# A change to a kernel

A Trainium2 kernel in raw Bass. Each change is traced through the code before it is run; then its result is given, and at the end why.

## The inputs

From the reference program:

~~~python
D_MODEL = 1024
BATCH = 1
SEQ = 512
DEPTH = 2
GRID_W = 64
CTX_LEN = 256
HEAD_DIM = 64
N_HEADS_A = 8
N_KV_A = 2
N_HEADS_B = 8
N_KV_B = 2
BRANCH_WIDTH = 512
CONV_K = 3
WINDOW = 128
Q_BLOCK = 128
N_BRANCH = 3
N_EXPERTS = 16
EXPERT_HIDDEN = 1024
CAPACITY_FACTOR = 2
ROPE_BASE = 10000.0
EPS = 1e-6
NEG_INF = -1e30
KV_A = N_KV_A * HEAD_DIM
KV_B = N_KV_B * HEAD_DIM
KV_END = 2 * KV_A + 2 * KV_B
OFF_QA = KV_END
OFF_QB = OFF_QA + N_HEADS_A * HEAD_DIM
OFF_CONV = OFF_QB + N_HEADS_B * HEAD_DIM
OFF_GATE = OFF_CONV + 3 * BRANCH_WIDTH
PROJ_WIDTH = OFF_GATE + N_BRANCH * D_MODEL
DEPTH_2 = 1
A_HEAD_DIM = 64
A_HEADS_PER_GROUP = 4
A_GROUPS = ((128, 1), (512, 4), (2048, 16))
A_HEADS = A_HEADS_PER_GROUP * len(A_GROUPS)
A_WIDTH = A_HEADS * A_HEAD_DIM
A_OUT = A_HEADS_PER_GROUP * A_HEAD_DIM
A_ROT_DIM = A_HEAD_DIM // 4
A_ROPE_THETA = 500000.0
B_HEADS = 8
B_NOPE = 64
B_ROPE = 32
B_QK = B_NOPE + B_ROPE
B_V = 64
B_Q_RANK = 512
B_KV_RANK = 256
B_ROPE_THETA = 10000.0
def setup_inputs(seed=0):
    out = dict(first_inputs(seed))
    for name, value in second_inputs(seed + 1).items():
        if name != "x":
            out[name + "_2"] = value
    return out
def setup_inputs(seed=0):
    import zlib
    import numpy as np
    out = dict(_drawn_inputs(seed))
    spreads = {}
    factors = {'g_mix': 3.532,
     'g_ffn': 4.627,
     'qg_a': 8.0,
     'kg_a': 8.0,
     'qg_b': 8.0,
     'kg_b': 8.0,
     'sink_b': 8.0,
     'b_gate_2': 64.0,
     'mla_q_norm_2': 22.68,
     'norm_mix_pre_2': 6.072,
     'mla_kv_norm_2': 8.0,
     'w_o_a_2': 3.127,
     'norm_mix_post_2': 8.0,
     'norm_mlp_pre_2': 8.0,
     'norm_mlp_post_2': 21.702}
    for name, (base, spread) in spreads.items():
        noise = np.random.default_rng([zlib.crc32(name.encode()), seed]).standard_normal(out[name].shape)
        drawn = base * np.exp(spread * noise) if base else spread * noise
        out[name] = __import__('jax').numpy.asarray(drawn.astype(out[name].dtype))
    for name, factor in factors.items():
        out[name] = (out[name] * factor).astype(out[name].dtype)
    return out
~~~

## The kernel

This version passes the check below. Parts that the changes do not touch are left out, as marked.

~~~python
from contextlib import ExitStack
import numpy as np
import concourse.bass as bass
from concourse import mybir
F32 = mybir.dt.float32
BF16 = mybir.dt.bfloat16
F32R = mybir.dt.float32r
U32 = mybir.dt.uint32
ALU = mybir.AluOpType
ACT = mybir.ActivationFunctionType
AX = mybir.AxisListType.X
D = 1024
# ... lines 13 to 15 left out
KD = 8
# ... lines 17 to 21 left out
KEPT = 3
def constants():
    f = np.float32
    p = np.arange(128)
    parts = {}
# ... lines 27 to 37 left out
    inv = (f(10000.0) ** (-np.arange(16, dtype=f) / f(16))).astype(f)
    ang = np.concatenate([(t // 64).astype(f)[:, None] * inv, (t % 64).astype(f)[:, None] * inv], 1).astype(f)
    turned = p.reshape(2, 2, 2, 16).transpose(0, 2, 1, 3).reshape(128)
    parts["cos1"], parts["sin1"] = (np.ascontiguousarray(t[turned]) for t in tables(ang, 0, 32, 64, 128))
    inv = (f(500000.0) ** (-(np.arange(8, dtype=f) * f(2.0) / f(16)))).astype(f)
    c2, s2 = tables((t.astype(f)[:, None] * inv).astype(f), 0, 8, 64, 128)
# ... lines 44 to 50 stand in the diff
    mw = near(128, -128, 256)
    i, j = p[:, None], p[None, :]
    m0 = np.concatenate([np.where(np.abs(4 * (i - j) + d) <= 64, 0.0, NEG) for d in range(3, -4, -1)], 1).astype(f)
    m1 = np.where(np.abs(i - j) <= 64, 0.0, NEG).astype(f)
    m2 = np.where((i - j) % 4 == 0, 0.0, NEG).astype(f)
# ... lines 56 to 58 left out
    at, off = {}, 0
    for n, a in parts.items():
        at[n] = (off, a.shape[1])
# ... lines 62 to 71 left out
    def up(self, stage, *name):
        self.n += 1
        assert self.settled or (stage, name) not in self.value
        self.value[stage, name] = self.n
        return self.sem, 1
    def at(self, stage, *name):
        return self.sem, self.value[stage, name] if self.settled else 1
class Banks:
    def __init__(self, tiles):
        self.tiles, self.of, self.held = tiles, {}, {}
# ... lines 82 to 84 left out
    def take(self, key, *freed):
        tile, when = self.queue.pop(0)
        self.queue.append((tile, freed))
        self.of[key] = tile
        return tile, when
    def hold(self, key, *freed):
        tile, when = self.queue.pop(0)
        self.held[key] = (tile, freed)
        self.of[key] = tile
        return tile, when
    def back(self, key):
        self.queue.append(self.held.pop(key))
class Tally:
    def then_inc(self, sem, by):
        return self
    def wait_ge(self, sem, value):
        return self
    def matmul(self, *a, **k):
        return self
    transpose = activation = tensor_tensor = scalar_tensor_tensor = tensor_scalar = matmul
    tensor_copy = tensor_reduce = reciprocal = max = match_replace = memset = dma_start = stream_shuffle = matmul
    max_index = indirect_dma_start = matmul
# ... lines 107 to 109 left out
    def wait_ge(self, sem, value):
        if self.counts.get(id(sem), 0) < value:
            self.counts[id(sem)] = value
            self.e.wait_ge(sem, value)
# ... lines 114 to 125 left out
class SeenVector(Seen):
    def __init__(self, e):
        super().__init__(e)
# ... lines 129 to 135 stand in the diff
        self.pieces, self.units, self.n, self.unit, self.plain, self.heads = [], [], 0, {}, {}, set()
    def split(self, name, cols, *pieces):
        first, size = self.n, 0
        for srcs, many in pieces:
            self.pieces.append(self.slots.add(srcs, many, "split", self.n))
# ... lines 141 to 146 left out
    def raw(self, name, srcs, many, *freed):
        self.plain[name] = len(self.pieces)
        self.pieces.append(self.slots.add(srcs, many, "plain", freed))
class Slots:
    def __init__(self, aps, sems, once=0, first=None):
        self.aps, self.sems, self.count, self.n, self.turn = aps, sems, [0] * len(sems), 0, len(aps) - once
        self.first = first or range(len(aps))
    def add(self, srcs, many, kind, what):
# ... lines 155 to 160 left out
def piece(*srcs):
    k, n, a = srcs[0].shape[0] // 128, srcs[0].shape[1], len(srcs)
    return [(lambda b, i=i: b[:, 0:k * n * a].rearrange("p (k a n) -> p k a n", k=k, a=a)[:, :, i],
             src.rearrange("(k p) n -> p k n", p=128)) for i, src in enumerate(srcs)], k * n * a
# ... lines 165 to 172 left out
def build(nc, I, cst, cmask, crope, at, out):
    ctx = ExitStack()
    with ctx:
# ... lines 176 to 181 left out
        AR = lambda a, n: arena[:, a:a + n]
# ... lines 183 to 186 left out
        tmp = sb("tmp", 5632)
        C = sb("consts", cst.shape[1])
        K = lambda n: C[:, at[n][0]:at[n][0] + at[n][1]]
        MB = sb("maskb", NMASK, BF16)
        ones = sb("ones", 128)
        PT = sb("PT", 256)
        mod = sb("mod", 2 * 96)
# ... lines 194 to 202 left out
        whole = ctx.enter_context(nc.psum_tensor("ps", [128, 4096], F32))
        bank = Banks([whole[:, 1024 * i:1024 * i + 1024] for i in range(4)])
# ... lines 205 to 215 left out
        halves = Slots([ring[:, i * 1024:(i + 1) * 1024] for i in range(2 * KEPT)], s_h)
        SIG = []
        def signals(*names):
            made = [Signal(sem(n)) for n in names]
            SIG.extend(made)
            return made
        p_pt, p_xt, p_mod, p_modt, dn, p_bo, p_n, a_hd, a_sc, a_tr, a_pv, p_br, p_rt, p_xs, e_in, e_tr, e_dn, e_cb, p_out = signals(
            "p_pt", "p_xt", "p_mod", "p_modt", "dn", "p_bo", "p_n", "a_hd", "a_sc", "a_tr", "a_pv", "p_br", "p_rt", "p_xs",
            "e_in", "e_tr", "e_dn", "e_cb", "p_out")
# ... lines 225 to 232 stand in the diff
            pass
        def dense_memory(n):
# ... lines 235 to 285 left out
        ident = K("ident")
        colA = lambda r: PT[:, r:r + 1]
        colB = lambda r: PT[:, 128 + r:129 + r]
# ... lines 289 to 295 stand in the diff
        raw2 = [tmp[:, 2304 + i * 768:3072 + i * 768] for i in range(2)]
        work = [tmp[:, i * 768:(i + 1) * 768] for i in range(5)]
        stat = [sm[:, 8 * i:8 * i + 8] for i in range(8)]
        xload = AR(R1, 6144).rearrange("p (c d) -> p c d", c=6)
        QO = AR(6144, 6144).rearrange("p (c t) -> p c t", c=8)
# ... lines 301 to 314 left out
        L_ = [AR(R2 + 768 * i, 768) for i in range(4)]
        affT = aff[:, 0:96].rearrange("p (t e) -> p t e", t=6)
        TAKE, PICK = aff[:, 96:112].bitcast(U32), aff[:, 112:144]
        BEST, FOUND, INDEX = L_[3][0:48, 0:64], L_[3][0:48, 64:128].bitcast(U32), L_[3][0:48, 128:192]
        wrv = wr[:, 0:256].rearrange("p (l k e) -> p l k e", l=2, k=8)
        def mod_source(m):
# ... lines 321 to 326 stand in the diff
                return piece(wb)
            half = wb.rearrange("(g c p) n -> g p c n", g=2, p=64)
            return [(lambda b, g=g: b[64 * g:64 * g + 64, 0:4 * n].rearrange("p (k n) -> p k n", k=4), half[g])
                    for g in (0, 1)], 4 * n
# ... lines 331 to 341 stand in the diff
            jobs += [(("r", 2 + 4 * a + c), head_halves(w_in, 512 + 512 * a + 64 * c, 256)) for a in (0, 1) for c in range(4)]
            jobs += [(("c", fp, part, f), column(w_in, 1536 + 512 * part + 256 * fp + 128 * f))
                     for fp in (0, 1) for part in (1, 2, 0) for f in (0, 1)]
            X.split(jobs[0][0], 128, jobs[0][1])
# ... lines 346 to 353 stand in the diff
                for d in range(KD):
                    t = 8 * br + d
                    if d % 2 == 0:
                        gate(t + 1)
                    if d % 2:
# ... lines 359 to 365 stand in the diff
        def expert_loads(l):
            found = []
            def add(name, src, *freed):
                srcs = [(lambda b: b, src.rearrange("(p k) n -> p (k n)", k=2)) if l else
                        (lambda b: b.rearrange("p (k n) -> p k n", k=2), src.rearrange("(k p) n -> p k n", p=128))]
# ... lines 371 to 418 left out
        def free_of(X, p):
            kind, what = X.pieces[p][3:5]
# ... lines 421 to 457 left out
        def sp_dense(e, X, before, between=None):
# ... lines 459 to 515 left out
        def pe_aside(e, X, name, what, M, kn, o, last, key, *freed):
# ... lines 517 to 522 left out
            e.wait_ge(*lo.at(X.key, X.units[u][1] - 1))
            for k in range(kn):
                e.wait_ge(*d_xl.at(X.key, what, k))
                for p, (w, h) in enumerate(((wh, m.XH), (wh, m.XL), (wl, m.XH))):
                    for n in (0, 1):
                        i = e.matmul(ps[0:M, 256 * n:256 * n + 256], w[:, k, o:o + M], h[:, 2 * k + n, 512:768],
                                     start=k == 0 and p == 0 and n == 0, stop=k == kn - 1 and p == 2, skip_group_check=True)
            if last:
                i.then_inc(*dn.up(X.key, u))
            else:
# ... lines 533 to 544 stand in the diff
            for g in range(4):
# ... lines 546 to 582 stand in the diff
                    e.wait_ge(*p_n.at(stage, k - 2))
                dst = bufs[k % 2]
# ... lines 585 to 590 left out
            e.activation(seen(dst[:, 0:T]), src, ACT.Square).then_inc(*n_sq.up(stage, k))
# ... lines 592 to 638 left out
        def act_start(e):
# ... lines 640 to 643 left out
            e.dma_start(sink[:, :], I["sink_b"].rearrange("l h -> (l h)").rearrange("(o n) -> o n", o=1).broadcast_to([128, 16])).then_inc(s_sk, 16)
            for l in (0, 1):
                e.dma_start(wrv[:, l], I["w_router"][l].rearrange("(k p) e -> p k e", p=128)).then_inc(s_r, 16)
            e.wait_ge(*d_st.at("st", "PT"))
            e.activation(sm[:, 0:16], PT[:, 128:144], ACT.Sigmoid).then_inc(*c_st.up("st", "sig"))
            for k in range(0, KD, 2):
                e.wait_ge(*p_xt.at("st", k))
                e.activation(XT[:, k, :], bank.of["xt", k][:, 0:T0], ACT.Copy).then_inc(*c_st.up("st", "xt", k))
            e.wait_ge(*c_st.at("st", "xt", 6))
            e.wait_ge(*d_st.at("st", "xt", 7))
            e.wait_ge(*d_st.at("st", "eps"))
# ... lines 655 to 661 stand in the diff
            e.memset(eps[:, :], EPS).then_inc(*d_st.up("st", "eps"))
            e.memset(cs[:, :], 0.0).then_inc(*d_st.up("st", "cs0"))
            e.memset(wr[:, 256:272], 0.0).then_inc(*d_st.up("st", "wr0"))
            e.wait_ge(*p_pt.at("st"))
            e.tensor_copy(PT[:, :], bank.of["pt"][:, 0:256]).then_inc(*d_st.up("st", "PT"))
            e.wait_ge(*c_st.at("st", "sig"))
            e.wait_ge(*d_st.at("st", "cs0"))
            e.tensor_tensor(csv[:, :, 0:2], PT[:, 128:144].rearrange("p (w k) -> p k w", w=2),
                            sm[:, 0:16].rearrange("p (w k) -> p k w", w=2), ALU.mult).then_inc(*d_st.up("st", "cs"))
            for k in range(1, KD, 2):
                e.wait_ge(*p_xt.at("st", k))
                e.tensor_copy(XT[:, k, :], bank.of["xt", k][:, 0:T0]).then_inc(*d_st.up("st", "xt", k))
            e.wait_ge(s_sk, 16)
# ... lines 675 to 681 stand in the diff
            e.wait_ge(s_rows, 16 * len(row_sources))
            e.transpose(ps[:, 0:128], rows[:, 0:128], ident)
            e.transpose(ps[:, 128:256], rows[:, 128:256], ident).then_inc(*p_pt.up("st"))
# ... lines 685 to 692 left out
            e.wait_ge(*d_st.at("st", "cs"))
# ... lines 694 to 696 left out
            for k in range(KD):
                pe_square(e, "n0", k, KD, T0, sqr[k % 2])
                for _ in range(1 + k % 2):
                    m += 1
                    pe_mod(e, m)
# ... lines 702 to 711 stand in the diff
                for w, (a, b) in enumerate(segs(T0)):
                    e.wait_ge(*d_y.at(X.key, k, w))
                    e.activation(m.XH[:, k, a:b], raw2[k % 2][:, a:b], ACT.Identity,
                                 bias=mcol(l, 0, k, w)).then_inc(*c_xh.up(X.key, "mod", k, w))
        def dve_split_mod(e, l, norm):
            m, X = MD[l], WX[l]
            def low(k):
                for w, (a, b) in enumerate(segs(T0)):
                    e.wait_ge(*c_xh.at(X.key, "mod", k, w))
                    e.scalar_tensor_tensor(out=m.XL[:, k, a:b], in0=raw2[k % 2][:, a:b], scalar=mcol(l, 0, k, w),
                                           in1=m.XHf[:, k, a:b], op0=ALU.add, op1=ALU.subtract).then_inc(*d_xl.up(X.key, "mod", k, w))
# ... lines 723 to 761 left out
        def dve_rope(e, stage, n, T, M, sin, dst, lo_, normed, swap=SWAP16):
# ... lines 763 to 770 left out
            e.wait_ge(*d_z.at(stage, n))
            if normed:
                e.tensor_tensor(y[:, 0:NX], y[:, 0:NX], z[:, 0:NX], ALU.add).then_inc(*d_s.up(stage, n))
                e.wait_ge(*d_s.at(stage, n))
                e.wait_ge(*c_ex.at(stage, n))
                e.tensor_tensor(dst, y[:, 0:T], sq[:, 0:T], ALU.mult).then_inc(*d_o.up(stage, n))
            else:
                e.tensor_tensor(dst, y[lo_:M, 0:NX], z[lo_:M, 0:NX], ALU.add).then_inc(*d_o.up(stage, n))
        def pe_proj(e, l):
# ... lines 780 to 795 stand in the diff
            for j, name in enumerate(CONV):
# ... lines 797 to 803 stand in the diff
                act_high(e, X, 0)
            act_split_mod(e, l)
            act_high(e, X, 1)
            e.wait_ge(*dn.at(X.key, X.unit["v"]))
            if l == 0:
                e.wait_ge(*d_st.at("st", "mask"))
            for n in (0, 1):
                c = min(4, 6 - 4 * n)
                src = bank.of[(X.key, "v"), n].rearrange("p (c d) -> p c d", c=4)
                e.activation(VT[:, 4 * n:4 * n + c], src[:, 0:c], ACT.Copy).then_inc(*c_ev.up(X.key, "v", n))
            gains = [colB(96 + l), colB(100 + l)] + [colB(94 + 4 * a + l) for a in (0, 1) for c in range(4)]
            for n in range(10):
                act_high(e, X, X.unit["r", n] + 1)
# ... lines 817 to 824 stand in the diff
            act_rope_norm(e, X.key, 9, rope_T(l, 9))
            T = T0 if l == 0 else NX
            for j, name in enumerate(CONV):
                _, fp, part, f = name
                u = X.unit[name]
                if j:
                    act_high(e, X, u + 1)
                if part == 1:
# ... lines 833 to 840 stand in the diff
        def dve_proj(e, l, norm):
            X = WX[l]
            if l == 0:
                dve_low(e, X, 0)
# ... lines 845 to 856 stand in the diff
            dve_rope(e, X.key, 9, rope_T(l, 9), 128, K("sin1"), dsts[9], 0, True)
            T = T0 if l == 0 else NX
            for j, name in enumerate(CONV):
                _, fp, part, f = name
# ... lines 861 to 866 left out
                if part == 2:
# ... lines 868 to 871 left out
                    e.tensor_scalar(v[:, 0:T], u[:, 0:T], cw(1), None, ALU.mult).then_inc(*d_cv.up(X.key, fp, f, "v1"))
                    e.wait_ge(*d_cv.at(X.key, fp, f, "v1"))
                    for a, b in segs(T):
                        e.scalar_tensor_tensor(out=v[:, a + 1:b], in0=u[:, a:b - 1], scalar=cw(0), in1=v[:, a + 1:b],
                                               op0=ALU.mult, op1=ALU.add).then_inc(*d_cv.up(X.key, fp, f, "v0", a))
                    for a, b in segs(T):
                        e.wait_ge(*d_cv.at(X.key, fp, f, "v0", a))
                        e.scalar_tensor_tensor(out=v[:, a:b - 1], in0=u[:, a + 1:b], scalar=cw(2), in1=v[:, a:b - 1],
                                               op0=ALU.mult, op1=ALU.add).then_inc(*d_cv.up(X.key, fp, f, "v" if b == T else "v2"))
                elif part == 0:
# ... lines 882 to 888 stand in the diff
                self.steps = [(s, g) for g, gr in enumerate(groups) for s in gr["steps"]]
# ... lines 890 to 931 left out
        def act_soft(e, A, i):
# ... lines 933 to 936 left out
            src, dst = A.units(i, A.scores(i)), A.units(i, A.P[i % 3])
# ... lines 938 to 950 left out
        def pe_turn(e, A, i, n):
            src = A.units(i, A.P[i % 3])
# ... lines 953 to 963 left out
        def act_turn(e, A, i):
# ... lines 965 to 967 left out
            dst, src = load_sides(A, i, 0)
            e.wait_ge(*a_tr.at(A.stage, i, 0))
            e.activation(dst, src, ACT.Copy).then_inc(*a_pt.up(A.stage, i))
        def dve_turn(e, A, i):
# ... lines 972 to 974 left out
            for n in range(1, A.last_load(i) + 1):
                dst, src = load_sides(A, i, n)
# ... lines 977 to 980 left out
        def pe_product(e, A, g):
            pv = A.groups[g]["pv"]
# ... lines 983 to 1053 left out
        def both_heads(PT, qs, many):
            PT = PT.rearrange("p (g c) q -> p g c q", g=2)
            return [([(g, b) for g in (0, 1) for b in (2 * n, 2 * n + 1)], PT[:, :, 2 * n:2 * n + 2, qs], 2) for n in range(many // 2)]
        def mixer_attention(l):
            groups = []
            PTB = MG.rearrange("p c t -> p (c t)").rearrange("p (b c q) -> p b c q", b=2, c=12)
            by_head = lambda PT: PT.rearrange("p (g c) q -> p g c q", g=2)
            for br in (0, 1):
                for c in range(4):
# ... lines 1063 to 1068 left out
                    for part in range(2):
                        PT = PTB[:, len(groups) % 2]
                        steps = []
                        for qb in (2 * part, 2 * part + 1):
# ... lines 1073 to 1079 left out
                            j0, o = ((0, 1), (0, 0), (2, 1), (2, 0))[qb]
# ... lines 1081 to 1096 left out
                        if br == 0:
                            turned_to = (range(6), (4, 5, 0, 1, 2, 3))
                            pv = [(x // 2, [(64 * g, val(turned_to[g][x], g), PT[:, 6 * g + x, :], 0, 256) for g in (0, 1)]) for x in range(6)]
                        else:
                            pv = [(1, [(64 * g, val((4, 5, 2 * part, 2 * part + 1)[x], g), PT[:, 6 * g + x, :], 0, 256) for g in (0, 1)]) for x in range(4)]
# ... lines 1102 to 1104 left out
                    if l == 0:
                        PT = PTB[:, len(groups) % 2]
# ... lines 1107 to 1110 left out
                        pv = [(1, [(64 * g, val(4 + x, g), PT[:, 6 * g + x, :], 0, 256) for g in (0, 1)]) for x in (0, 1)]
                        groups.append(dict(steps=[dict(U=4, stride=256, width=256, scale=0.125, sink=both, prods=prods, apart=(None, None), loads=loads)],
                                           pv=pv, out=QO[:, ch_, 512:768]))
# ... lines 1114 to 1155 left out
        def pe_merge(e, l):
            X = WX[l]
            T = T0 if l == 0 else NX
# ... lines 1159 to 1167 stand in the diff
                                pe_branch0(e, br, d, dd, d_wg.at(X.key, t - 1 + dd))
# ... lines 1169 to 1180 stand in the diff
            X = WX[l]
            T = T0 if l == 0 else NX
            for br in range(3):
# ... lines 1184 to 1190 left out
                for d in range(KD):
                    t = 8 * br + d
                    act_high(e, X, X.unit["g", br, d] + 1)
                    e.wait_ge(*dn.at(X.key, X.unit["g", br, d]))
# ... lines 1195 to 1202 stand in the diff
            for d in range(KD):
                e.wait_ge(*(l_ma.at(X.key, 16 + d)))
                e.activation(MD[l].XH[:, d, 0:T], MG[:, d, 0:T], ACT.Copy).then_inc(*c_xh.up(X.key, "out", d))
            for d in range(KD):
                act_high(e, X, X.unit["o", d] + 1)
                if d:
                    e.wait_ge(*d_xo.at(X.key, d - 1))
                    act_square(e, f"f{l}", d - 1, XT[:, d - 1, 0:T], T, sqr, tmp[:, 2304:3072])
            e.wait_ge(*d_xo.at(X.key, KD - 1))
            act_square(e, f"f{l}", KD - 1, XT[:, KD - 1, 0:T], T, sqr, tmp[:, 2304:3072])
            act_rstd(e, f"f{l}", KD, T, D)
        def dve_merge(e, l):
            X = WX[l]
            T = T0 if l == 0 else NX
            def weigh(br, d):
# ... lines 1218 to 1222 left out
                e.tensor_tensor(g if br else MG[:, d, 0:T], g, ps[:, 0:T], ALU.mult).then_inc(*d_wg.up(X.key, t))
            def low(d):
                e.wait_ge(*c_xh.at(X.key, "out", d))
                e.tensor_tensor(MD[l].XL[:, d, 0:T], MG[:, d, 0:T], MD[l].XHf[:, d, 0:T], ALU.subtract).then_inc(*d_xl.up(X.key, "out", d))
            for br in range(3):
# ... lines 1228 to 1230 left out
                    else:
                        dve_branch0(e, br, c)
# ... lines 1233 to 1240 stand in the diff
                                low(k)
# ... lines 1242 to 1252 stand in the diff
                    e.scalar_tensor_tensor(out=XT[:, d, a:b], in0=bank.of[X.key, "o", d][:, a:b], scalar=mcol(l, 2, d, w), in1=XT[:, d, a:b],
                                           op0=ALU.mult, op1=ALU.add).then_inc(*d_xo.up(X.key, *((d,) if b == T else (d, "x"))))
        def pool_merge(e, l):
            X = WX[l]
            T = T0 if l == 0 else NX
            for br in (1, 2):
                for d in range(KD):
                    t = 8 * br + d
                    e.wait_ge(*d_wg.at(X.key, t))
# ... lines 1262 to 1270 left out
        def pe_choice(e, l):
# ... lines 1272 to 1277 left out
            e.wait_ge(*d_st.at("st", "wr0"))
            for k in range(KD):
                e.wait_ge(*r_act.at(st, "h", k))
                for a, b in segs(T):
                    i = e.matmul(ps[32 * (k % 4):32 * (k % 4) + 32, a:b], wr[:, 128 * l + 16 * k:128 * l + 16 * k + 32], HT[:, k, a:b],
                                 start=k < 4, stop=k > 3, skip_group_check=True)
            i.then_inc(*p_rt.up(st, "lgp"))
            ps, when = bank.take((st, "lg"), r_dve.at(st, "af"))
            for w in when:
# ... lines 1287 to 1293 stand in the diff
                e.wait_ge(*w)
            e.wait_ge(*r_dve.at(st, "mu"))
            for a, b, cap, c0, c1 in sides:
                r = 8 * c0
                for c in range(c0, c1):
                    i = e.matmul(ps[r:r + 16, 128 * (c - c0):128 * (c - c0) + 128], affT[:, c, :], ident, start=c == c0, stop=True,
                                 skip_group_check=True)
# ... lines 1301 to 1386 left out
        def dve_choice(e, l):
# ... lines 1388 to 1422 left out
            src = E
            for r in range(8):
# ... lines 1425 to 1434 left out
                src = dst
            e.wait_ge(*r_dve.at(st, "found", 7))
            if l == 0:
                e.tensor_copy(INDEX[0:48, 0:32], FOUND[0:48, 0:32]).then_inc(*r_dve.up(st, "index", "c"))
                e.tensor_copy(INDEX[0:16, 32:64], FOUND[0:16, 32:64]).then_inc(*r_dve.up(st, "index"))
            else:
                e.tensor_copy(INDEX[0:16, :], FOUND[0:16, :]).then_inc(*r_dve.up(st, "index"))
# ... lines 1442 to 1444 left out
                e.tensor_copy(TAKE[0:64, :], ps[0:64, 0:16]).then_inc(*r_dve.up(st, "take", "x"))
                e.tensor_scalar(TAKE[64:96, :], ps[64:96, 512:528], float(NX), None, ALU.add).then_inc(*r_dve.up(st, "take"))
                e.tensor_copy(PICK[:, 16:32], ps[:, 528:544]).then_inc(*r_dve.up(st, "pick", "c"))
            else:
                e.tensor_copy(TAKE[:, 0:8], ps[:, 16:24]).then_inc(*r_dve.up(st, "take"))
            e.tensor_copy(PICK[:, 0:16], ps[:, 16:32]).then_inc(*r_dve.up(st, "pick"))
        MANY = NE // 2
        DONE = [("in", 0), ("in", 1)] + [x for p in range(1, MANY) for x in (("in", 2 * p), ("dn", p - 1), ("in", 2 * p + 1))] + [("dn", MANY - 1)]
# ... lines 1453 to 1462 left out
        def slot_of(l, name):
            s, arrived = arrival[l][name]
            return ES[l].aps[s].rearrange("p (k n) -> p k n", k=2), arrived
        def emptied(e, l, n):
            if n < 0:
                return
            kind, x = DONE[n]
# ... lines 1470 to 1563 left out
        def pe_inner(e, l, x):
# ... lines 1565 to 1570 left out
            for k2 in range(4):
                for w in (0, 1):
                    W, arrived = slot_of(l, ("in", x, k2, w))
# ... lines 1574 to 1597 left out
        def pe_outer(e, l, p):
# ... lines 1599 to 1604 left out
            for f2 in range(4):
                W, arrived = zip(*[slot_of(l, ("dn", p, f2, x)) for x in (0, 1)])
# ... lines 1607 to 1781 left out
        KH, QH, VH = ch(2048, 8), ch(6144, 8), AR(Z + 10240, 2048).rearrange("p (c d) -> p c d", c=4)
# ... lines 1783 to 1806 left out
        def dilated_attention():
            groups = []
            PTD = AR(Z + 11264, 6144).rearrange("p (b c q) -> p b c q", b=2, c=12)
            for c in (0, 1):
                val = lambda g, j, h: VD[:, j, 256 * g + 64 * (2 * c + h):256 * g + 64 * (2 * c + h) + 64]
                for part in (0, 1):
                    PT = PTD[:, len(groups) % 2]
# ... lines 1814 to 1825 left out
                    pv = [(1 + j // 2, [(64 * h, val(0, j, h), PT[:, 8 * h + j, :], 0, 256) for h in (0, 1)]) for j in range(4)]
# ... lines 1827 to 1830 left out
        def latent_attention():
            groups = []
            PTM = tmp[:, 0:4096].rearrange("p (b c q) -> p b c q", b=2, c=8)
            for hp in range(4):
                for part in (0, 1):
                    PT = PTM[:, len(groups) % 2]
# ... lines 1837 to 1842 left out
                    pv = [(j // 2, [(64 * g, VH[:, j, 64 * (2 * hp + g):64 * (2 * hp + g) + 64], PT[:, 4 * g + j, :], 0, 256) for g in (0, 1)])
# ... lines 1844 to 1849 left out
        def pe_second(e):
# ... lines 1851 to 1911 left out
            def back(k, c):
                e.wait_ge(*(l_an if k % 2 else d_an).at("no", "x", k))
                i = e.transpose(bank.of["back", c][:, k * 128:(k + 1) * 128], X_(k)[:, c], ident)
                if k == KD - 1:
                    i.then_inc(*p_out.up("back", c))
# ... lines 1917 to 1927 left out
            for f in range(32):
# ... lines 1929 to 1931 left out
                for c in range(4):
# ... lines 1933 to 1937 left out
                    for p, (h, w) in enumerate(((x2.XH, wh), (x2.XH, wl), (x2.XL, wh))):
                        for n in (0, 512):
                            i = e.matmul(ps[:, n:n + 512], ff_part(h, f)[c], w[:, 0, n:n + 512], start=f == 0 and p == 0, stop=f == 31 and p == 2,
                                         skip_group_check=True)
# ... lines 1942 to 2149 left out
                e.tensor_copy(BACK[c], quarters(bank.of["back", c])).then_inc(*d_out.up("fin", "back", c))
# ... lines 2151 to 2311 left out
    arrays, aps = {}, {}
# ... lines 2313 to 2315 left out
        aps[name] = nc.dram_tensor("in_" + name, a.shape, F32, kind="ExternalInput").ap()
    c, at, masks, rope = constants()
# ... lines 2318 to 2325 left out
~~~

## The check

Each version is built for the chip and then run in the instruction-level simulator with its race detector on. The run must end, and the outputs must be finite and agree with the reference within bounds. A version can fail by a data race, a semaphore race, a deadlock, NaN or inf, wrong values, a read of memory that it has not written, or a refusal by the build. The simulator fills memory that was never written with NaN and refuses most reads of bytes that still belong to an earlier tile.

## Change 1, to the kernel above

~~~diff
--- before.py
+++ after.py
@@ -44,7 +44,7 @@
     inv = (f(10000.0) ** (-(np.arange(16, dtype=f) * f(2.0) / f(32)))).astype(f)
     c3, s3 = tables((t.astype(f)[:, None] * inv).astype(f), 64, 16, 96, 96)
     parts["iota"] = np.broadcast_to(np.arange(NX, dtype=f)[None], (128, NX))
-    parts["fold"] = (p[:, None] % 32 == np.arange(16)[None, :]).astype(f)
+    parts["fold"] = (p[:, None] % 32 == np.arange(32)[None, :]).astype(f)
     k = np.arange(-512, 512)[None, :]
     q = p[:, None]
     near = lambda r, a, b: np.where(np.abs(q - k[:, a + 512:b + 512]) <= r, 0.0, NEG).astype(f)
@@ -129,7 +129,7 @@
         self.tensor_tensor, self.scalar_tensor_tensor, self.tensor_scalar = e.tensor_tensor, e.scalar_tensor_tensor, e.tensor_scalar
         self.tensor_copy, self.tensor_reduce, self.reciprocal = e.tensor_copy, e.tensor_reduce, e.reciprocal
         self.max, self.match_replace, self.memset, self.stream_shuffle = e.max, e.match_replace, e.memset, e.stream_shuffle
-        self.max_index = e.max_index
+        self.max_index, self.transpose = e.max_index, e.transpose
 class Weights:
     def __init__(self, key, slots):
         self.key, self.slots = key, slots
@@ -225,8 +225,8 @@
         c_st, c_mod, hi, c_xh, c_ev, c_sq, c_ln, c_ex, n_sq, n_ln, n_rs, a_ex, a_pt, a_rb, g_sg, r_act, c_xs, e_si, e_y, c_out = signals(
             "c_st", "c_mod", "hi", "c_xh", "c_ev", "c_sq", "c_ln", "c_ex", "n_sq", "n_ln", "n_rs", "a_ex", "a_pt", "a_rb", "g_sg",
             "r_act", "c_xs", "e_si", "e_y", "c_out")
-        d_st, d_mod, lo, d_y, d_xl, d_sw, d_z, d_s, d_o, d_cv, a_rm, a_ng, a_su, a_rc, a_tl, a_ov, d_wg, d_xo, r_dve, e_hb, e_ht, e_st, d_lz, d_ff, d_an, d_out = signals(
-            "d_st", "d_mod", "lo", "d_y", "d_xl", "d_sw", "d_z", "d_s", "d_o", "d_cv", "a_rm", "a_ng", "a_su", "a_rc", "a_tl", "a_ov",
+        d_st, d_mod, d_md, lo, d_y, d_xl, d_sw, d_z, d_s, d_o, d_cv, a_rm, a_ng, a_su, a_rc, a_tl, a_ov, d_wg, d_xo, r_dve, e_hb, e_ht, e_st, d_lz, d_ff, d_an, d_out = signals(
+            "d_st", "d_mod", "d_md", "lo", "d_y", "d_xl", "d_sw", "d_z", "d_s", "d_o", "d_cv", "a_rm", "a_ng", "a_su", "a_rc", "a_tl", "a_ov",
             "d_wg", "d_xo", "r_dve", "e_hb", "e_ht", "e_st", "d_lz", "d_ff", "d_an", "d_out")
         l_rc, l_na, l_ma, l_an = signals("l_rc", "l_na", "l_ma", "l_an")
         class Mem:
@@ -289,7 +289,11 @@
         csv = cs[:, :].rearrange("p (k w) -> p k w", w=32)
         modv = mod[:, :].rearrange("p (l j w) -> p l j w", l=2, w=2)
         A1v = A1[:, :].rearrange("p (l m k w) -> p l m k w", l=2, m=2, w=2)
-        MR = tmp[:, 3840:4352]
+        MR0 = TR = tmp[:, 3840:4352]
+        ACC = [tmp[:, 4352 + 512 * i:4864 + 512 * i] for i in (0, 1)]
+        RS = tmp[:, 5376:5632].rearrange("p (s q w b) -> p s q w b", s=2, q=4, w=2)
+        MODS = [(pair, q) for pair in range(1, 6) for q in range(4)]
+        vectors = lambda g: (0, 1) if MODS[g][0] < 4 else (0,)
         mcol = lambda l, which, k, w: modv[:, l, 8 * which + k, w:w + 1]
         sqr = [tmp[:, i * 768:(i + 1) * 768] for i in range(2)]
         rst = tmp[:, 1536:2304]
@@ -321,6 +325,17 @@
             l, n2, nb, k = m // 48, m // 16 % 3, m // 8 % 2, m % 8
             o = 2048 * n2 + 1024 * nb
             return [(lambda b: b, I["w_ada"][l][128 * k:128 * k + 128, o:o + 1024])], 1024
+        def mod_quarter(g, c):
+            pair, q = MODS[g]
+            o = 2048 * (pair % 3) + 512 * q
+            return piece(I["w_ada"][pair // 3][256 * c:256 * c + 256, o:o + 512])
+        def mods_beside_conv(j):
+            return [(j // 4, j % 4)] if j < 8 else []
+        def mods_beside_gate(l, t):
+            i = t // 2
+            return [((2, 12)[l] + i, 2 * (t % 2) + c) for c in (0, 1)] if i < (10, 8)[l] else []
+        def folds_beside_gate(l, t):
+            return [MODS[g][0] for g in ((2, 12)[l] + t // 2 - 2,) if t % 2 == 0 and 0 <= t // 2 - 2 < (10, 8)[l] and MODS[g][1] == 3]
         def branch(l, br, d, n):
             wb = I["w_branch"][l][br][:, 128 * d:128 * d + n]
             if br == 2:
@@ -331,11 +346,11 @@
         def mixer_weights(l):
             X = Weights(f"x{l}", halves)
             w_in = I["w_in"][l]
-            def mods(*tiles):
-                if l == 0:
-                    for m in tiles:
-                        X.raw(("mod", m), *mod_source(m), p_mod, "mod", m)
-            mods(*range(16))
+            for m in range(16) if l == 0 else ():
+                X.raw(("mod", m), *mod_source(m), p_mod, "mod", m)
+            def mods(parts):
+                for g, c in parts:
+                    X.raw(("mods", g, c), *mod_quarter(g, c), d_md, "mod", g, 2 * c + 1, vectors(g)[-1])
             X.split("v", 256, *[piece(*[w_in[512 * q:512 * q + 512, 256 * a + 128:256 * a + 256] for a in (0, 1)])
                                 for q in (0, 1)])
             jobs = [((("r", a)), head_halves(w_in, 256 * a, 64)) for a in (0, 1)]
@@ -346,8 +361,8 @@
             for j in range(len(jobs)):
                 if j + 1 < len(jobs):
                     X.split(jobs[j + 1][0], 128, jobs[j + 1][1])
-                if j < 16:
-                    mods(16 + 2 * j, 17 + 2 * j)
+                if l == 0 and j > 9:
+                    mods(mods_beside_conv(j - 10))
             gate = lambda t: X.split(("g", t // 8, t % 8), 128, column(w_in, 3072 + 128 * t))
             gate(0)
             for br in range(3):
@@ -359,7 +374,7 @@
                         X.split(("b", br, d), 256, branch(l, br, d - 1, 256))
                         if t < 23:
                             gate(t + 1)
-                    mods(48 + 2 * t, 49 + 2 * t)
+                    mods(mods_beside_gate(l, t))
             for d in range(KD):
                 X.split(("o", d), 128, column(I["w_out"][l], 128 * d))
             return X
@@ -533,12 +548,12 @@
                 i.then_inc(*p_br.up(X.key, "aside", name, o))
         def pe_mod(e, m):
             X = WX[0]
-            pair, nb, k = m // 16, m // 8 % 2, m % 8
-            if m % 16 == 0:
-                ps, when = bank.hold(("mod", pair), c_mod.at("mod", pair))
+            nb, k = m // 8, m % 8
+            if m == 0:
+                ps, when = bank.hold("mod", c_mod.at("mod"))
                 for w in when:
                     e.wait_ge(*w)
-            ps = bank.of["mod", pair]
+            ps = bank.of["mod"]
             p = X.plain["mod", m]
             e.wait_ge(*X.pieces[p][5])
             w = halves.aps[X.pieces[p][0]]
@@ -546,37 +561,82 @@
                 i = e.matmul(ps[32 * g:32 * g + 32, 256 * nb:256 * nb + 256], csv[:, k, :], w[:, 256 * g:256 * g + 256],
                              start=k == 0, stop=k == 7)
             i.then_inc(*p_mod.up("mod", m))
-            if m % 16 == 15:
-                bank.back(("mod", pair))
-        def act_mod(e, pair):
-            e.wait_ge(*p_mod.at("mod", 16 * pair + 15))
-            if pair:
-                e.wait_ge(*p_modt.at("mod", pair - 1))
-            e.activation(MR, bank.of["mod", pair][:, 0:512], ACT.Copy).then_inc(*c_mod.up("mod", pair))
-        def pe_modt(e, pair):
+            if m == 15:
+                bank.back("mod")
+        def act_mod(e):
+            e.wait_ge(*p_mod.at("mod", 15))
+            e.activation(MR0, bank.of["mod"][:, 0:512], ACT.Copy).then_inc(*c_mod.up("mod"))
+        def pe_modt(e):
+            ps, when = bank.take("modt", d_mod.at("mod", 0, 1))
+            for w in when:
+                e.wait_ge(*w)
+            e.wait_ge(*c_mod.at("mod"))
+            for c in range(4):
+                i = e.transpose(ps[:, 128 * c:128 * c + 128], MR0[:, 128 * c:128 * c + 128], ident)
+            i.then_inc(*p_modt.up("mod", 0))
+        def dve_mod(e):
+            e.wait_ge(*p_modt.at("mod", 0))
+            pv = bank.of["modt"][:, 0:512].rearrange("p (n h g w) -> p n g h w", n=2, h=2, g=4)
+            for nb in (0, 1):
+                o = modv[:, 0, 8 * nb:8 * nb + 8, :].rearrange("p (g h) w -> p g h w", h=2)
+                b = PT[:, 32 + 8 * nb:40 + 8 * nb].rearrange("p (g h) -> p g h", h=2)
+                e.tensor_tensor(o, pv[:, nb, :, :, 0:2], b.unsqueeze(3).broadcast_to([128, 4, 2, 2]),
+                                ALU.add).then_inc(*d_mod.up("mod", 0, nb))
+            dve_gain(e, 0)
+        def dve_gain(e, pair):
+            l, m = pair // 3, pair % 3 // 2
+            g = PT[:, 16 * m + 8 * l:16 * m + 8 * l + 8].unsqueeze(2).broadcast_to([128, 8, 2])
+            e.wait_ge(*d_mod.at("mod", pair, 1))
+            e.scalar_tensor_tensor(out=A1v[:, l, m], in0=modv[:, l, 24 * m + 8:24 * m + 16, :], scalar=1.0, in1=g,
+                                   op0=ALU.add, op1=ALU.mult).then_inc(*d_mod.up("mod", pair, "A"))
+        def dve_mod_part(e, X, g, c):
+            s, srcs, many, kind, what, arrived = X.pieces[X.plain["mods", g, c]]
+            e.wait_ge(*arrived)
+            for k in (2 * c, 2 * c + 1):
+                src = halves.aps[s][:, 512 * (k % 2):512 * (k % 2) + 512]
+                for w in vectors(g):
+                    if k == 0:
+                        if g:
+                            e.wait_ge(*d_md.at("turn", g - 1, w if w in vectors(g - 1) else 0))
+                        e.tensor_scalar(ACC[w], src, csv[:, 0, w:w + 1], None, ALU.mult).then_inc(*d_md.up("mod", g, k, w))
+                        continue
+                    e.wait_ge(*d_md.at("mod", g, k - 1, w))
+                    e.scalar_tensor_tensor(out=ACC[w], in0=src, scalar=csv[:, k, w:w + 1], in1=ACC[w], op0=ALU.mult,
+                                           op1=ALU.add).then_inc(*d_md.up("mod", g, k, w))
+            if c < 3:
+                return
+            pair, q = MODS[g]
+            if q == 0 and pair > 2:
+                e.wait_ge(*p_modt.at("mod", pair - 2))
+            for w in vectors(g):
+                e.wait_ge(*d_md.at("mod", g, KD - 1, w))
+                if w or g:
+                    e.wait_ge(*(d_md.at("sum", g, 0) if w else d_md.at("sum", g - 1, vectors(g - 1)[-1])))
+                e.transpose(TR, ACC[w]).then_inc(*d_md.up("turn", g, w))
+                e.wait_ge(*d_md.at("turn", g, w))
+                e.tensor_reduce(RS[:, pair % 2, q, w], TR.rearrange("p (b i) -> p b i", i=32), AX, ALU.add).then_inc(*d_md.up("sum", g, w))
+        def pe_fold(e, pair):
             ps, when = bank.take(("modt", pair), d_mod.at("mod", pair, 1))
             for w in when:
                 e.wait_ge(*w)
-            e.wait_ge(*c_mod.at("mod", pair))
-            for c in range(4):
-                i = e.transpose(ps[:, 128 * c:128 * c + 128], MR[:, 128 * c:128 * c + 128], ident)
+            g = MODS.index((pair, 3))
+            many = len(vectors(g))
+            e.wait_ge(*d_md.at("sum", g, many - 1))
+            sums = RS[:, pair % 2, :, 0:many].rearrange("p q w (k g) -> p g q w k", g=4)
+            for g in range(4):
+                i = e.matmul(ps[32 * g:32 * g + 32, 0:16 * many].rearrange("p (q w k) -> p q w k", q=4, w=many), K("fold"), sums[:, g],
+                             start=True, stop=True)
             i.then_inc(*p_modt.up("mod", pair))
-        def dve_mod(e, pair):
+        def dve_fold(e, pair):
             l, n2 = pair // 3, pair % 3
+            many = len(vectors(MODS.index((pair, 3))))
             e.wait_ge(*p_modt.at("mod", pair))
-            pv = bank.of["modt", pair][:, 0:512].rearrange("p (n h g w) -> p n g h w", n=2, h=2, g=4)
-            for nb in (0, 1):
-                j0 = 16 * n2 + 8 * nb
-                o = modv[:, l, j0:j0 + 8, :].rearrange("p (g h) w -> p g h w", h=2)
-                b = PT[:, 32 + 48 * l + j0:40 + 48 * l + j0].rearrange("p (g h) -> p g h", h=2)
-                e.tensor_tensor(o, pv[:, nb, :, :, 0:2], b.unsqueeze(3).broadcast_to([128, 4, 2, 2]),
-                                ALU.add).then_inc(*d_mod.up("mod", pair, nb))
+            ps = bank.of["modt", pair][:, 0:16 * many].rearrange("p (q w k) -> p q k w", q=4, w=many)
+            o = modv[:, l, 16 * n2:16 * n2 + 16, 0:many].rearrange("p (q k) w -> p q k w", q=4)
+            b = PT[:, 32 + 48 * l + 16 * n2:48 + 48 * l + 16 * n2].rearrange("p (q k) -> p q k", q=4)
+            e.tensor_tensor(o, ps, b.unsqueeze(3).broadcast_to([128, 4, 4, many]), ALU.add).then_inc(*d_mod.up("mod", pair, 1))
             if n2 != 1:
-                m = n2 // 2
-                g = PT[:, 16 * m + 8 * l:16 * m + 8 * l + 8].unsqueeze(2).broadcast_to([128, 8, 2])
-                e.wait_ge(*d_mod.at("mod", pair, 1))
-                e.scalar_tensor_tensor(out=A1v[:, l, m], in0=modv[:, l, 24 * m + 8:24 * m + 16, :], scalar=1.0, in1=g,
-                                       op0=ALU.add, op1=ALU.mult).then_inc(*d_mod.up("mod", pair, "A"))
+                dve_gain(e, pair)
         def act_square(e, stage, k, src, T, bufs, total=None, seen=lambda t: t):
             if total is None:
                 if k > 1:
@@ -655,7 +715,7 @@
             for k in range(KD):
                 act_square(e, "n0", k, XT[:, k, :], T0, sqr)
             act_rstd(e, "n0", KD, T0, D)
-            act_mod(e, 0)
+            act_mod(e)
         def dve_start(e):
             e.memset(rows, 0.0).then_inc(*d_st.up("st", "zero"))
             e.memset(ones[:, :], 1.0).then_inc(*d_st.up("st", "ones"))
@@ -675,7 +735,7 @@
             e.tensor_scalar(less[:, :], sink[:, :], -1.0, None, ALU.mult).then_inc(*d_st.up("st", "less"))
             e.wait_ge(s_m, 16)
             e.tensor_copy(MB[:, :], AR(R2, NMASK)).then_inc(*d_st.up("st", "mask"))
-            dve_mod(e, 0)
+            dve_mod(e)
         def pe_start(e):
             ps, _ = bank.take("pt", d_st.at("st", "PT"))
             e.wait_ge(s_c, 16)
@@ -702,10 +762,9 @@
             while m < 15:
                 m += 1
                 pe_mod(e, m)
-            pe_modt(e, 0)
+            pe_modt(e)
         ROPED = [("r", n) for n in range(10)]
         CONV = [("c", fp, part, f) for fp in (0, 1) for part in (1, 2, 0) for f in (0, 1)]
-        pair_at = {7: 1, 15: 2}
         def act_split_mod(e, l):
             m, X = MD[l], WX[l]
             for k in range(KD):
@@ -780,16 +839,8 @@
             X = WX[l]
             pe_values3(e, X, "v", 6, lambda k: d_xl.at(X.key, "mod", k, 1), (X.key, "v"),
                        c_ev.at(X.key, "v", 0), c_ev.at(X.key, "v", 1))
-            def mods(j):
-                if l == 0:
-                    if j - 1 in pair_at:
-                        pe_modt(e, pair_at[j - 1])
-                    if j < 16:
-                        pe_mod(e, 16 + 2 * j)
-                        pe_mod(e, 17 + 2 * j)
             for n in range(10):
                 pe_linear3(e, X, ("r", n), 128, rope_T(l, n), (X.key, "r", n), c_sq.at(X.key, n))
-                mods(n)
                 if n:
                     pe_head_sums(e, X.key, n - 1, rope_T(l, n - 1))
             pe_head_sums(e, X.key, 9, rope_T(l, 9))
@@ -797,7 +848,6 @@
                 _, fp, part, f = name
                 freed = (c_ev.at(X.key, "u", fp, f), d_cv.at(X.key, fp, f, "u"), d_cv.at(X.key, fp, f, "o"))[(1, 2, 0).index(part)]
                 pe_linear3(e, X, name, 128, T0 if l == 0 else NX, (X.key,) + name, freed)
-                mods(10 + j)
         def act_proj(e, l):
             X = WX[l]
             if l == 0:
@@ -817,8 +867,6 @@
                 if n == 0:
                     e.wait_ge(*d_xl.at(X.key, "mod", KD - 1, 1))
                 act_rope_in(e, X.key, n, rope_T(l, n), 128, gains[n], dn.at(X.key, X.unit["r", n]), True)
-                if l == 0 and n in pair_at:
-                    act_mod(e, pair_at[n])
                 if n:
                     act_rope_norm(e, X.key, n - 1, rope_T(l, n - 1))
             act_high(e, X, X.unit[CONV[0]] + 1)
@@ -833,8 +881,6 @@
                     e.wait_ge(*dn.at(X.key, u))
                     e.wait_ge(*(d_cv.at(X.key, 0, f, "v") if fp else d_o.at(X.key, 8 + f)))
                     e.activation(work[f][:, 0:T], bank.of[(X.key,) + name][:, 0:T], ACT.Copy).then_inc(*c_ev.up(X.key, "u", fp, f))
-                if l == 0 and 10 + j in pair_at:
-                    act_mod(e, pair_at[10 + j])
         def pool_proj(e, l):
             for n in range(10):
                 pool_rope(e, WX[l].key, n, 128, K("cos1"))
@@ -845,12 +891,8 @@
             dve_split_mod(e, l, norm)
             dve_low(e, X, 1)
             dsts = [KT[:, a, :] for a in (0, 1)] + [QO[:, c, 0:rope_T(l, 2)] for c in range(8)]
-            def mods(j):
-                if l == 0 and j - 1 in pair_at:
-                    dve_mod(e, pair_at[j - 1])
             for n in range(10):
                 dve_low(e, X, X.unit["r", n] + 1)
-                mods(n)
                 if n:
                     dve_rope(e, X.key, n - 1, rope_T(l, n - 1), 128, K("sin1"), dsts[n - 1], 0, True)
             dve_low(e, X, X.unit[CONV[0]] + 1)
@@ -882,7 +924,8 @@
                     e.wait_ge(*dn.at(X.key, X.unit[name]))
                     e.wait_ge(*d_cv.at(X.key, fp, f, "v"))
                     e.tensor_tensor(OC[:, c, 0:T], v[:, 0:T], ps[:, 0:T], ALU.mult).then_inc(*d_cv.up(X.key, fp, f, "o"))
-                mods(10 + j)
+                for g, part_ in mods_beside_conv(j) if l == 0 else ():
+                    dve_mod_part(e, X, g, part_)
         class Att:
             def __init__(self, stage, groups, P, PT):
                 self.stage, self.groups, self.P, self.PT = stage, groups, P, PT
@@ -1159,9 +1202,9 @@
             for br in range(3):
                 for d in range(KD):
                     t = 8 * br + d
-                    if l == 0 and t in (8, 16):
-                        pe_modt(e, 2 + t // 8)
                     pe_linear3(e, X, ("g", br, d), 128, T, (X.key, "g", t), g_sg.at(X.key, t))
+                    for pair in folds_beside_gate(l, t):
+                        pe_fold(e, pair)
                     if d % 2:
                         for dd in (0, 1):
                             if l == 0:
@@ -1169,12 +1212,7 @@
                                 continue
                             pe_aside(e, X, ("b", br, d), br, 128, 4, 128 * dd, dd, (X.key, "b", br, d - 1 + dd),
                                      d_wg.at(X.key, t - 1 + dd))
-                    if l == 0:
-                        pe_mod(e, 48 + 2 * t)
-                        pe_mod(e, 49 + 2 * t)
             for d in range(KD):
-                if l == 0 and d == 2:
-                    pe_modt(e, 5)
                 pe_linear3(e, X, ("o", d), 128, T, (X.key, "o", d), d_xo.at(X.key, d), low=(lambda k: d_xl.at(X.key, "out", k)) if d == 0 else None)
             pe_total(e, f"f{l}", KD, T, tmp[:, 2304:3072], sqr[0])
         def act_merge(e, l):
@@ -1195,8 +1233,6 @@
                     if t > 4:
                         e.wait_ge(*(d_wg.at(X.key, t - 5) if t < 13 else l_ma.at(X.key, t - 5)))
                     e.activation(work[t % 5][:, 0:T], bank.of[X.key, "g", t][:, 0:T], ACT.Sigmoid).then_inc(*g_sg.up(X.key, t))
-                    if l == 0 and t % 8 == 7:
-                        act_mod(e, 3 + t // 8)
                     if d % 2:
                         act_high(e, X, X.unit["b", br, d] + 1)
             e.wait_ge(*dn.at(X.key, X.unit["g", 2, 7]))
@@ -1233,8 +1269,8 @@
                 for d in range(KD):
                     t = 8 * br + d
                     dve_low(e, X, X.unit["g", br, d] + 1)
-                    if l == 0 and t in (8, 16):
-                        dve_mod(e, 2 + t // 8)
+                    for pair in folds_beside_gate(l, t - 1):
+                        dve_fold(e, pair)
                     if d % 2:
                         if br == 2 and d == 7:
                             for k in range(6):
@@ -1242,11 +1278,11 @@
                         weigh(br, d - 1)
                         dve_low(e, X, X.unit["b", br, d] + 1)
                         weigh(br, d)
+                    for g, part in mods_beside_gate(l, t):
+                        dve_mod_part(e, X, g, part)
             low(6)
             low(7)
             for d in range(KD):
-                if l == 0 and d == 2:
-                    dve_mod(e, 5)
                 dve_low(e, X, X.unit["o", d] + 1)
                 e.wait_ge(*dn.at(X.key, X.unit["o", d]))
                 for w, (a, b) in enumerate(segs(T)):
@@ -1287,7 +1323,7 @@
                 e.wait_ge(*w)
             e.wait_ge(*r_act.at(st, "lgp"))
             for c in range(ntc):
-                i = e.matmul(ps[:, 16 * c:16 * c + 16], L_[1][:, 128 * c:128 * c + 128], K("fold"), start=c == 0, stop=True, skip_group_check=True)
+                i = e.matmul(ps[:, 16 * c:16 * c + 16], L_[1][:, 128 * c:128 * c + 128], K("fold")[:, 0:16], start=c == 0, stop=True, skip_group_check=True)
             i.then_inc(*p_rt.up(st, "lg"))
             ps, when = bank.take((st, "E"), r_dve.at(st, "E"))
             for w in when:
~~~

### Trace

1. The diff, hunk by hunk.
   - `fold` goes from 16 to 32 columns in the consts.
   - `SeenVector` gains `transpose`.
   - Semaphore `d_md` is added.
   - `MR` becomes `MR0 = TR` (tmp 3840:4352), `ACC` takes 4352:5376, and `RS` takes 5376:5632. `MODS` has 20 entries, and `vectors` gives one or two columns.
   - `mod_quarter`, `mods_beside_conv`, `mods_beside_gate` and `folds_beside_gate` schedule the work.
   - `mixer_weights` loads 16 raw tiles first, then quarters beside the convolutions and gates.
   - `pe_mod`, `act_mod`, `pe_modt` and `dve_mod` now serve pair 0 only. `dve_gain`, `dve_mod_part`, `pe_fold` and `dve_fold` are new.
   - The projection and merge loops lose the old calls and gain the new ones. The router slices `K("fold")[:, 0:16]`.

2. Fold arithmetic. After `e.transpose(TR, ACC[w])`, the Trainium skill (VectorE) says that DVE transposes independent 32×32 blocks. So `TR[32a+i, 32b+j] = ACC[32a+j, 32b+i]`. The reduce leaves `RS[32a+i, b]`, the sum over j. `fold[p, m] = (p % 32 == m)` then adds the four values of a, giving column 32b+i of the quarter. The wanted place is column 128k+32g+i, so b = 4k+g. The code has `(k g)` with g inner and writes partitions `32 * g`. The layout is right.

3. Widths. `RS` is 2·4·2·16 = 256 columns, which matches 5632−5376. `K("fold")` is now [128, 32] for a 32-partition output, and the router's slice keeps its old 16 columns. The consts grow by 64 bytes per partition.

4. Loaded data. `mod_quarter(g, c)` brings rows 256c to 256c+255, 512 wide, as two k blocks. The consumer takes `512 * (k % 2)` for k = 2c and 2c+1, multiplied by `csv[:, k, w:w + 1]`. That is the same row-to-partition pairing that `pe_mod` uses. The destination `16 * n2 + 4q + k` matches the source offset `2048 * (pair % 3) + 512 * q`.

5. Does any quarter go missing?
   - Convolutions j = 0..7 give g = 0, 1 with c = 0..3.
   - Layer 0 gates give i = 0..9, so g = 2..11; t = 0 gives (2, 0), (2, 1) and t = 1 gives (2, 2), (2, 3).
   - Layer 1 gates give g = 12..19.
   - All 20 are there, and loader and DVE call the same functions.

6. Fold times. In layer 0, t = 6 gives g = 3 (pair 1), t = 14 gives g = 7 (pair 2), and t = 22 gives g = 11 (pair 3). In layer 1, t = 10 gives g = 15 (pair 4) and t = 18 gives g = 19 (pair 5). DVE makes g = 3 at t = 2, 3, ahead of PE's wait on its `sum` at t = 6. DVE folds at t+1, and t−1 = −1 is odd, so nothing runs there. All values for layer 0's `o` phase come before it.

7. Could PE and DVE wait in a circle? PE's fold of pair 1 waits for `sum` of g = 3, issued by DVE at the end of t = 3. DVE at t = 7 waits for `p_modt` after PE's gate 6. Pair 3's first quarter set, t = 12 and 13, waits for `p_modt` of pair 1, raised at t = 6. Pair 5 waits for pair 3, raised in layer 0. Pieces are loaded in the order DVE uses them: `b`, gate t+1, then mods. No cycle shows; `free_of` and the loader are left out.

8. Reuse of scratch.
   - k = 0 of g waits for `turn` of g−1 before overwriting `ACC`.
   - `turn` waits for the earlier `sum` before overwriting `TR`.
   - `sum` waits for its `turn`.
   - `TR` shares bytes with `MR0`; PE's read of those ends at `p_modt` "mod", 0, which `dve_mod` waits for earlier on DVE.
   - The `RS` half of pair 3 waits for pair 1's fold.
   - A ring slot is freed by the last vector at k = 2c+1. The w = 0 read is earlier on DVE, and the Trainium skill calls VectorE's queue strict FIFO.
   - Whether hidden code uses tmp 4352:5632 at the same time cannot be settled from the printed lines.

9. Semaphores. Names under `d_md` are distinct by `mod`/`turn`/`sum`, g, k and w. DVE alone raises it. Each `d_mod` name is raised once: ("mod", 0, 0), ("mod", 0, 1), ("mod", pair, 1) and "A". No `Signal.up` assertion follows.

10. PSUM and operands. `pe_fold` writes four disjoint quadrants, each with `start=True`, so no group clears another's bits; the skill's PSUM page gives the clear per bank and quadrant. The moving operand has three free dims, `q w k`. DVE reads one PSUM tensor in `dve_fold`; the bias is in SBUF. The bank is freed by `d_mod` "mod", pair, 1.

11. Which bytes of `mod` are written now? `vectors(g)` is `(0, 1) if MODS[g][0] < 4 else (0,)`, so pairs 4 and 5 have `many = 1`. `dve_fold` writes `o = modv[:, l, 16 * n2:16 * n2 + 16, 0:many]`. For pair 5 (l = 1, n2 = 2) that is `modv[:, 1, 32:48, 0:1]`. Column w = 1 of j = 32..47 is skipped; for pair 4, so is w = 1 of j = 16..31. Does anything read them? Gate and shift reads go through `mcol` per segment. In layer 1's `o` phase T is NX, and its w = 1 part is not visited.

12. Does `dve_gain` restrict itself likewise? For pair 5, `n2 != 1` holds and `dve_gain(e, 5)` sets l = 1, m = 1. It reads `in0=modv[:, l, 24 * m + 8:24 * m + 16, :]`, which is `modv[:, 1, 32:40, :]`, both columns. `g` is broadcast to `[128, 8, 2]` and the output `A1v[:, 1, 1]` has both columns too. So the instruction reads eight w = 1 elements per partition that no fold wrote.

13. Could another writer have filled them? Before the change `dve_mod` wrote `pv[..., 0:2]`, both columns, for every pair. `mod` is its own tensor, `sb("mod", 2 * 96)`, and 2·48·2 = 192 uses it exactly. `dve_start`, seen whole between the code and the diff, clears `rows`, `ones`, `eps`, `cs` and `wr[:, 256:272]`, never `mod`. The diff adds no memset. Some start lines on other engines are left out, but the old code had no need to clear `mod`. Pair 0 and pair 3 write both columns, so their gains are sound.

14. Consequence. The instruction runs on every schedule, in layer 1's merge at t = 19. It reads fill NaN, and the product `(NaN + 1) * g` lands in `A1v[:, 1, 1, :, 1]`. Layer 1's later work covers only the NX columns with w = 0, so outputs may stay finite. The check nevertheless counts such a read of unwritten memory as a failure.

15. Weighing. Arithmetic, counts, waits and PSUM groups close. The certain fault is the two-column read in `dve_gain` for pair 5 against a one-column write. Nothing found comes before it. The forecast is a read of memory never written. The same event could be reported as NaN on the way.

Verdict before the run: it reads memory that it has not written, or goes out of bounds (chance of passing: 9 in 100).

### Result

The version read memory that it had not written, or went out of bounds.

~~~text
RuntimeError: Attempt to read data for sbuf tensor mod (id: 12) accessed memory that's partially uninitialized
~~~

## Trying a fix

Step 12 found this fault. The message's `mod` (id: 12) is the tensor behind `modv`; its uninitialized part is the w = 1 column of `modv[:, 1, 32:40, :]`, skipped by the one-column fold of pair 5. The gain must take that same width.

~~~diff
--- before.py
+++ after.py
@@ -586,7 +586,8 @@
         def dve_gain(e, pair):
             l, m = pair // 3, pair % 3 // 2
-            g = PT[:, 16 * m + 8 * l:16 * m + 8 * l + 8].unsqueeze(2).broadcast_to([128, 8, 2])
+            many = 2 if pair < 4 else 1
+            g = PT[:, 16 * m + 8 * l:16 * m + 8 * l + 8].unsqueeze(2).broadcast_to([128, 8, many])
             e.wait_ge(*d_mod.at("mod", pair, 1))
-            e.scalar_tensor_tensor(out=A1v[:, l, m], in0=modv[:, l, 24 * m + 8:24 * m + 16, :], scalar=1.0, in1=g,
+            e.scalar_tensor_tensor(out=A1v[:, l, m, :, 0:many], in0=modv[:, l, 24 * m + 8:24 * m + 16, 0:many], scalar=1.0, in1=g,
                                    op0=ALU.add, op1=ALU.mult).then_inc(*d_mod.up("mod", pair, "A"))
         def dve_mod_part(e, X, g, c):
~~~

Pairs 0 and 3 keep both columns, and pair 5 now reads and writes only w = 0, which its fold fills. Waits, counts and space stay the same. `dve_fold` already uses a one-wide broadcast of this kind. The remaining risk is a left-out line that reads the w = 1 half of `A1` or `mod` in layer 1, or a scratch race in `tmp` that the first stop hid; both look less likely than a pass. Chance of passing: 85 in 100.

The patched version passed the check.

The run confirms that the one-column gain is enough in the simulator; the patched version was not run on a chip. The patch cures the fault: pair 5's gain no longer reads bytes that nobody wrote. It gives up no overlap and no part of the change. The doubts about left-out readers and `tmp` did not come true in this run.

## Why change 1 failed

The deciding rule is the check's: a VectorE instruction's read of unwritten SBUF fails, whether or not anything uses the result. In the kernel before the change, `dve_mod` added `pv[:, nb, :, :, 0:2]` for every pair, and that full width protected the gain.

On a chip the extra column, `A1v[:, 1, 1, :, 1]`, would be computed from whatever those bytes of `mod` held. The passing version never writes that column there and passes, so nothing appears to use it; only the checker objects (not run on a chip).

The trace in hindsight. Steps 11 to 13 decided it, and what they say of `mod` and the gain holds. One side remark in step 13 is false: `dve_start` does not clear `ones` and `eps`, it sets them to 1.0 and `EPS`. It never clears `mod` or writes its layer 1 part, so the conclusion stands. Pair 2 also reaches `dve_gain`, and its fold writes both columns, so its gain is sound too. The run stopped at the read, so the NaN that step 14 carries into `A1v` was never shown. The patched version settles the open doubts for the simulator: the hidden uses of tmp 4352:5632 in step 8, and the loader and `free_of` left out in step 7. The trace named no second fault.

To carry over. When a change narrows what a producer writes for some cases, check each consumer of that buffer, including helpers shared with the wide cases, for slices such as `:` that still span the old width.
